# A change to a kernel

A Trainium2 kernel in raw Bass. Each change is traced through the code before it is run; then its result is given, and at the end why.

## The inputs

From the reference program:

~~~python
D_MODEL = 1024
BATCH = 1
SEQ = 1024
DEPTH = 1
DEC_BATCH = 1
DEC_SEQ = 32
PAST_LEN = 512
CHUNK = 64
N_HEADS = 16
N_KV_HEADS = 4
HEAD_DIM = 64
GROUP = N_HEADS // N_KV_HEADS
ROT_DIM = HEAD_DIM // 4
ROPE_THETA = 500000.0
WINDOW = 128
WIN_CHUNKS = WINDOW // CHUNK
ATTN_SCALE = HEAD_DIM ** -0.5
LRU_WIDTH = D_MODEL
LRU_BLOCKS = 16
LRU_BLOCK_DIM = LRU_WIDTH // LRU_BLOCKS
LRU_C = 8.0
CONV_W = 4
D_FF = -(-8 * D_MODEL // (3 * 256)) * 256
Q_W = N_HEADS * HEAD_DIM
KV_W = N_KV_HEADS * HEAD_DIM
N_IN = Q_W + 2 * KV_W + 2 * LRU_WIDTH + 2 * D_MODEL
IN_SPLITS = (Q_W, Q_W + KV_W, Q_W + 2 * KV_W, Q_W + 2 * KV_W + LRU_WIDTH, Q_W + 2 * KV_W + 2 * LRU_WIDTH)
RMS_EPS = 1e-6
NEG_INF = -1e30
kernel_name = "hybrid_swa_sink_rglru_streaming_step"
_drawn_inputs = setup_inputs
def setup_inputs(seed: int = 0) -> dict:
    key = jax.random.key(seed)
    ks = jax.random.split(key, 26)
    f32 = jnp.float32
    nrm = lambda k, shape, s: jax.random.normal(k, shape, f32) * s
    u = jax.random.uniform(ks[16], (DEPTH, LRU_WIDTH), f32, minval=0.9, maxval=0.999)
    base = u ** (1.0 / LRU_C)
    lru_lambda = jnp.log(base) - jnp.log1p(-base)
    return {
        "x_prompt": nrm(ks[0], (BATCH, SEQ, D_MODEL), 1.0),
        "x_sample": nrm(ks[1], (DEC_BATCH, DEC_SEQ, D_MODEL), 1.0),
        "cache_k": nrm(ks[2], (DEPTH, DEC_BATCH, WINDOW, N_KV_HEADS, HEAD_DIM), 1.0),
        "cache_v": nrm(ks[3], (DEPTH, DEC_BATCH, WINDOW, N_KV_HEADS, HEAD_DIM), 1.0),
        "state_conv": nrm(ks[4], (DEPTH, DEC_BATCH, CONV_W - 1, LRU_WIDTH), 1.0),
        "state_lru": nrm(ks[5], (DEPTH, DEC_BATCH, LRU_WIDTH), 0.5),
        "attn_norm": 1.0 + nrm(ks[6], (DEPTH, D_MODEL), 0.05),
        "w_in": nrm(ks[7], (DEPTH, D_MODEL, N_IN), D_MODEL ** -0.5),
        "q_norm": 1.0 + nrm(ks[8], (DEPTH, HEAD_DIM), 0.05),
        "k_norm": 1.0 + nrm(ks[9], (DEPTH, HEAD_DIM), 0.05),
        "sinks": nrm(ks[10], (DEPTH, N_HEADS), 0.5),
        "conv_w": nrm(ks[11], (DEPTH, CONV_W, LRU_WIDTH), CONV_W ** -0.5),
        "conv_b": nrm(ks[12], (DEPTH, LRU_WIDTH), 0.01),
        "w_rg": nrm(ks[13], (DEPTH, LRU_BLOCKS, LRU_BLOCK_DIM, LRU_BLOCK_DIM), LRU_BLOCK_DIM ** -0.5),
        "b_rg": nrm(ks[14], (DEPTH, LRU_WIDTH), 0.01),
        "w_ig": nrm(ks[15], (DEPTH, LRU_BLOCKS, LRU_BLOCK_DIM, LRU_BLOCK_DIM), LRU_BLOCK_DIM ** -0.5),
        "b_ig": nrm(ks[17], (DEPTH, LRU_WIDTH), 0.01),
        "lru_lambda": lru_lambda,
        "w_attn_out": nrm(ks[18], (DEPTH, Q_W, D_MODEL), Q_W ** -0.5),
        "w_lru_out": nrm(ks[19], (DEPTH, LRU_WIDTH, D_MODEL), LRU_WIDTH ** -0.5),
        "w_o": nrm(ks[20], (DEPTH, D_MODEL, D_MODEL), D_MODEL ** -0.5),
        "ffn_norm": 1.0 + nrm(ks[21], (DEPTH, D_MODEL), 0.05),
        "w_gate_up": nrm(ks[22], (DEPTH, D_MODEL, 2 * D_FF), D_MODEL ** -0.5),
        "w_down": nrm(ks[23], (DEPTH, D_FF, D_MODEL), D_FF ** -0.5),
    }
def setup_inputs(seed=0):
    import zlib
    import numpy as np
    out = dict(_drawn_inputs(seed))
    spreads = {}
    factors = {'q_norm': 8.0, 'sinks': 64.0, 'b_rg': 23.002, 'b_ig': 8.0}
    for name, (base, spread) in spreads.items():
        noise = np.random.default_rng([zlib.crc32(name.encode()), seed]).standard_normal(out[name].shape)
        drawn = base * np.exp(spread * noise) if base else spread * noise
        out[name] = __import__('jax').numpy.asarray(drawn.astype(out[name].dtype))
    for name, factor in factors.items():
        out[name] = (out[name] * factor).astype(out[name].dtype)
    return out
~~~

## The kernel

This version passes the check below. Parts that the changes do not touch are left out, as marked.

~~~python
import math
from contextlib import ExitStack
import numpy as np
import concourse.bass as bass
from concourse import mybir
D = 1024
SEQ, DEC = 1024, 32
T = SEQ + DEC
PAST = 512
CHUNK, WINDOW, HD, KVH = 64, 128, 64, 4
ROT, THETA = HD // 4, 500000.0
FF = 2816
# ... lines 13 to 15 left out
NB = 3
# ... lines 17 to 41 left out
class Count:
# ... lines 43 to 46 left out
    def enter(self, reg, first, per):
        self.entry, self.first, self.per, self.reg = self.at, first, per, reg
        self.at -= per * first
    def leave(self, trips):
        assert self.at == self.entry - self.per * self.first + self.per, "the loop's body advances by `per`"
# ... lines 52 to 56 left out
        self.bank, self.before, self.after, self.unit, self.done = bank, before, after, unit, done
class Plan:
# ... lines 59 to 76 left out
    def loop(self, reg, first, jobs, units):
        for u in self.uses[:self.banks]:
            u.enter(reg, first, jobs // self.banks)
        self.jobs.enter(reg, first, jobs - units)
        self.units.enter(reg, first, units)
# ... lines 82 to 89 left out
A_UNIT, B_UNIT, Q_UNIT = (46, 47, 50, 53, 56, 59, 62, 65), 38, (36, 48, 54, 60)
EARLY = [(8 * _g - 2 if _g else 0) + u for _g in range(GROUPS) for u in range(L_FRONT)] + [30, 31, 34, 35, 36, 37]
for _g in range(GROUPS):
    EARLY += [A_UNIT[2 * _g], B_UNIT + 2 * _g, B_UNIT + 2 * _g + 1, A_UNIT[2 * _g + 1]]
    EARLY += [Q_UNIT[_g + 1], Q_UNIT[_g + 1] + 1] if _g < GROUPS - 1 else []
EARLY_N = len(EARLY)
WLO_UNITS, WAO_UNITS = (12, 20, 28, 32), (51, 57, 63, 66)
WO_UNIT, FF_UNIT = 68, 68 + KC
HALF = T // 2
QB = HALF // 2
KQ = 4
SLOTS = 4
PRODUCTS = 7
F_TILES = FF // P
LRU_OUT, ATTN_OUT, OUT, GATE_UP, DOWN = 0, 1, 2, 3, 4
DOWN_ROWS = (4, 4, 3)
PHASES = DOWN + len(DOWN_ROWS)
PAIRS = (KC // 2, KC // 2, KC // 2, F_TILES) + (KC // 2,) * len(DOWN_ROWS)
PHASE_FIRST = tuple(sum(PAIRS[:t]) for t in range(PHASES + 1))
N_PAIRS = PHASE_FIRST[PHASES]
# ... lines 110 to 120 stand in the diff
def phase_of(p):
    return max(t for t in range(PHASES) if PHASE_FIRST[t] <= p)
def by_rows(t):
    return t in (LRU_OUT, ATTN_OUT) or t >= DOWN
def chunks_of(t):
    return DOWN_ROWS[t - DOWN] if t >= DOWN else KQ
def products_of(p):
    return len(PLAIN_ORDER) if p == PLAIN else PRODUCTS
def in_fp32(p, r):
    t = phase_of(p)
    return p == PLAIN or p == X_FIRST[t] and r in FP32[t]
SPLIT = [(p, r) for p in range(N_PAIRS) for r in range(products_of(p)) if not in_fp32(p, r)]
SPLIT_AT = {pr: i for i, pr in enumerate(SPLIT)}
ENDED = [sum(2 * products_of(q) for q in range(p)) for p in range(N_PAIRS + 1)]
SPLITS = [sum(q < p for q, _ in SPLIT) for p in range(N_PAIRS + 1)]
def ended(p, r, n=1):
# ... lines 137 to 144 stand in the diff
    return t in (LRU_OUT, ATTN_OUT, PHASES - 1)
def loads(p):
    return 16 * sum(1 + two_loads(phase_of(q)) for q in range(p % 2, p + 1, 2))
def res_loads(p):
    def bufs(q):
        t = phase_of(q)
        return {LRU_OUT: (q % 2,), ATTN_OUT: (0, 1), OUT: (0,), GATE_UP: ()}.get(t, ((q - PHASE_FIRST[DOWN]) % 2,))
    return {b: 16 * sum(b in bufs(q) for q in range(p + 1)) for b in bufs(p)}
def w_high_after():
    at = {(0, 3): SPLIT[:SLOTS]}
    for s in range(SLOTS, len(SPLIT)):
        p, r = SPLIT[s - SLOTS]
        made, k = SPLIT[s]
        first = made - 1
        if first in X_FIRST[1:]:
            if k in (1, 2, 3):
                p, r = first, k + 2
            elif k == 0 and first == X_FIRST[GATE_UP]:
                p, r = first, 0
        at.setdefault((p, r), []).append(SPLIT[s])
    return at
def x_high_after():
    at = {(0, 0): [(LRU_OUT, 2)], (0, 1): [(LRU_OUT, 4), (LRU_OUT, 5)], (0, 2): [(LRU_OUT, 3)], (0, 4): [(LRU_OUT, 6)]}
    for t in range(1, PHASES):
        f = X_FIRST[t]
        if t == GATE_UP:
            order = {(f, 0): (5, 2), (f, 1): (3,), (f, 2): (4,), (f, 4): (6,)}
        elif t == OUT:
# ... lines 173 to 181 left out
def build(nc, small_in, x_in, cs_in, w_in, kc_in, vc_in, y_out, kp_out, vp_out, ks_out, vs_out, tail_out):
# ... lines 183 to 195 left out
    with ctx:
        def tensor(stack, name, shape, dt=f32):
            return stack.enter_context(nc.sbuf_tensor(name, shape, dt))
        def sem(name):
            return ctx.enter_context(nc.semaphore(name))
# ... lines 201 to 252 left out
        wsh, wsl, xh, xl = [], [], [], []
# ... lines 254 to 256 left out
        def x_slot(k):
            xh.append(tensor(ctx, f"xh{k}", [P, KQ, HALF], f32r))
            xl.append(tensor(ctx, f"xl{k}", [P, KQ, HALF], f32r))
# ... lines 260 to 267 left out
        for k in range(4, PRODUCTS):
            x_slot(k)
        bank = [ctx.enter_context(nc.psum_tensor(f"bank{i}", [P, 512], f32)) for i in range(8)]
# ... lines 271 to 279 left out
        def quarter(t, r, c):
            nc_ = chunks_of(t)
            return acc[:, r * nc_:(r + 1) * nc_, toks(c)]
        def t2_of(t):
            return fifth if t == LRU_OUT else quarter(t, 0, 1)
        def x_part(t, k):
            if k in (2, 6):
                return t2_of(t)
            return quarter(t, *{0: (0, 0), 1: (0, 1), 3: (0, 0), 4: (1, 0), 5: (1, 1)}[k])
        def w_quarter(p, m, k):
# ... lines 290 to 293 left out
            return rows[:, 0:chunks_of(phase_of(p)), m, k, :]
        def w_sum_of(p, i):
            return wsum[:, i, 0:chunks_of(phase_of(p)) * P].rearrange("p (c n) -> p c n", n=P)
# ... lines 297 to 299 left out
        def w_slot(slots, p, r):
            return slots[SPLIT_AT[p, r] % SLOTS][:, 0:chunks_of(phase_of(p)) * P].rearrange("p (c n) -> p c n", n=P)
# ... lines 302 to 318 left out
        x32_done, xh_done, xl_done, xlp_done = sem("x_normed"), sem("x_high"), sem("x_low"), sem("x_low_pool")
        zero_done = sem("sums_zeroed")
        vg_done, pad_done, conv_done, tail_done = sem("lru_vectors"), sem("conv_pads"), sem("conv_taps"), sem("tails")
        xch_done, xcl_done, a_done, tau_done = sem("conv_high"), sem("conv_low"), sem("lru_a"), sem("lru_tau")
        ix_done, aa_done, msq_done, mult_done = sem("lru_gated_x"), sem("lru_a_squared"), sem("lru_mult_squared"), sem("lru_mult")
        one_done, b_done, h_done, prod_done = sem("lru_first_mult"), sem("lru_b"), sem("lru_h"), sem("lru_product")
        v_stored, kv_stored, cs_loaded = [sem(f"v_stored{i}") for i in range(2)], sem("kv_stored"), sem("rope_loaded")
        ss_done, rot_done, std_done = sem("qk_sumsq"), sem("qk_rotated"), sem("qk_std")
        rot_used, t1_done, rsum_done, rrec_done, rope_done = (
            sem("rope_sin"), sem("rope_cos"), sem("rope_sum"), sem("qk_rstd"), sem("rope_done"))
        k_stored = [sem(f"k_stored{i}") for i in range(2)]
        mb_stored, merged, gated_done = [sem(f"mb_stored{i}") for i in range(2)], sem("merged"), sem("attn_gated")
        kvg_loaded, kz_done = sem("kv_group_loaded"), sem("key_zeros")
        snk_done = sem("sinks_done")
        s_done, t_done, o_done = sem("scores_done"), sem("probs_transposed"), sem("attended")
        mx_done, nm0_done, nm_done = sem("row_max"), sem("neg_max"), sem("sink_less_max")
        exp_done, den_done, rc_done, p_done = sem("exp_done"), sem("denominator"), sem("denominator_inverse"), sem("probs_done")
        pt_done, ot_done = sem("probs_t_copied"), sem("o_copied")
        ot_stored = [sem(f"o_stored{i}") for i in range(2)]
        t_stored = [sem(f"gates_stored{i}") for i in range(NB)]
# ... lines 339 to 345 stand in the diff
        v_done, x1_stored, acc_copied = sem("residual_added"), sem("x1_stored"), sem("first_rows_copied")
        wg_done, plain_done, plain_silu = sem("weights_scaled"), sem("plain_scaled"), sem("plain_silu")
        x1sq_done, ssum_done = sem("x1_squared"), sem("x1_sumsq")
        ssall_done, std2_done, rstd2_done, n2_done = sem("x1_sumsq_all"), sem("x1_std"), sem("x1_rstd"), sem("n2_done")
        silu_done, h0_done, h1_done = sem("silu_done"), sem("hidden_first_half"), sem("hidden_second_half")
        h_stored, part_stored = [sem(f"hidden_stored{i}") for i in range(2)], [sem(f"part_stored{i}") for i in range(2)]
        stored = sem("outputs_stored")
        block = ctx.enter_context(nc.Block())
        def wait(eng, s, value):
            if isinstance(value, int):
                if value > 0:
                    eng.wait_ge(s, value)
            else:
                v = eng.to_reg(value) if eng is nc.gpsimd else eng.snap(value)
                eng.wait_ge(small_in_s, 32)
                eng.wait_ge(s, v)
        @block.gpsimd
        def _(pool):
            def split(i, u, first):
                wait(pool, raw_loaded[u], 16 * i + 16)
                if not first:
                    wait(pool, unit_done, 2 * i + u - 1)
                for half in range(2):
# ... lines 369 to 371 left out
                    nc.gpsimd.tensor_tensor(wl[:, u, c], wraw[:, u, c], wh[:, u, c].bitcast(f32), ALU.subtract)\
# ... lines 373 to 375 left out
            for i in range(KC * NB):
                c, n = i % KC, i // KC
                if c % 4:
                    pool.wait_ge(xh_done, i + 1)
                    nc.gpsimd.tensor_tensor(actl[:, c, blk(n)], x32[:, c % 4, :], acth[:, c, blk(n)].bitcast(f32),
                                            ALU.subtract).then_inc(xlp_done, 1)
# ... lines 382 to 384 left out
            def w_sum(p, i):
                q = p - 1 - (p - 1 == PLAIN)
                if i == 0:
                    pool.wait_ge(praw_in[p % 2], loads(p))
                    if p == 0:
                        pool.wait_ge(unit_done, EARLY_N)
                    elif in_fp32(q, 1):
                        pool.wait_ge(mm_done, ended(q, 1))
                    a, b, op = w_quarter(p, 1, 0), w_quarter(p, 1, 1), ALU.add
                elif i == 1:
                    pool.wait_ge(wsum_done, 4 * nth(p) + 1)
                    if p and in_fp32(q, 5):
                        pool.wait_ge(mm_done, ended(q, 5))
                    elif p:
                        pool.wait_ge(wlo_done, SPLIT_AT[q, 5] + 1)
                    a, b, op = w_sum_of(p, 0), w_quarter(p, 0, 0), ALU.subtract
                elif i == 2:
                    pool.wait_ge(wsum_done, 4 * nth(p) + 1)
                    a, b, op = w_quarter(p, 0, 0), w_quarter(p, 1, 0), ALU.subtract
                else:
                    if in_fp32(p, 2):
                        pool.wait_ge(mm_done, ended(p, 2))
                    else:
                        pool.wait_ge(wlo_done, SPLIT_AT[p, 2] + 1)
                    a, b, op = w_quarter(p, 0, 1), w_sum_of(p, 1), ALU.subtract
                dst = (w_sum_of(p, 0), w_sum_of(p, 1), w_quarter(p, 1, 0), w_sum_of(p, 1))[i]
                nc.gpsimd.tensor_tensor(dst, a, b, op).then_inc(wsum_done, 1)
            def w_low(p, r):
# ... lines 413 to 443 stand in the diff
            def mm(*args, **kw):
                return nc.tensor.matmul(*args, **kw)
            def weights(ahead=0, half=0):
                wait(pe, split_done, 4 * plan.units.value(ahead) + 2 * half + 2)
            def products(out, lhs, rhs, cols, first, last):
                mm(out, lhs[0], rhs[0][cols], start=first, stop=False)
                mm(out, lhs[0], rhs[1][cols], start=False, stop=False)
                return mm(out, lhs[1], rhs[0][cols], start=False, stop=last)
            def dense_block(slot, n, rh, rl, each=None, ahead=0, before=None):
                job = plan.take(last=n == NB - 1)
                wait(pe, free[job.bank], job.before)
                out = bank[job.bank][:, 0:BW]
                for k in range(KC):
                    if n == 0 and k % 4 == 0:
                        weights(ahead, k // 4)
                    if before:
                        before(n, k)
                    w = slice(k * P, (k + 1) * P)
                    for lhs, rhs in ((wh, rh), (wh, rl), (wl, rh)):
                        i = mm(out, lhs[:, slot, w], rhs[:, k, blk(n)], start=k == 0 and rhs is rh and lhs is wh,
# ... lines 464 to 483 left out
            def lru_front(g, first):
                if first:
# ... lines 486 to 534 left out
            def qk(base, late=None, attended=None):
                for i in range(2):
                    for n in range(NB):
# ... lines 538 to 541 left out
                        if late:
                            qk_aux(*late)
                        late = (base, NB * i + n, job.bank, job.after)
                return late
            late = qk(0)
            late = qk(6, late)
# ... lines 548 to 582 left out
            def group(g, late):
                done = [0, 0]
                def each():
                    done[0] += 1
                    if done[0] == 9:
                        qk_aux(*late)
                    if done[1] < ASLOTS and done[0] == step_mm(done[1]):
                        if done[1] == 0:
                            wait(pe, rope_done, 6 * g + 12)
                            wait(pe, kvg_loaded, KVG_DMAS * (g + 1))
                            wait(pe, kz_done, 2)
                        attention_step(g, done[1])
                        done[1] += 1
                for i in range(4):
                    dense(i % 2, acth, actl, each)
                assert done[1] == ASLOTS and done[0] == SIDE_MM
                return qk(6 * g + 12, attended=AU * (g + 1)) if g < GROUPS - 1 else None
            for b in (RING_A, RING_A + 1):
                pe.wait_ge(free[b], plan.uses[b].value())
            plan.ring(RING_A)
# ... lines 603 to 612 stand in the diff
                elif t == LRU_OUT:
                    pe.wait_ge(prod_done, KC)
                elif t == OUT:
                    pe.wait_ge(merged, MERGED_LRU + {0: 8, 4: 16, 5: 15}[k])
                elif t == GATE_UP:
                    pe.wait_ge(n2_done, {0: 8, 4: 16, 5: 12}[k])
                else:
                    pe.wait_ge(xs_in, X_LOADED[t])
            def w_ready(p, r):
                if r in (1, 2, 3, 5):
                    pe.wait_ge(wsum_done, 4 * nth(p) + {1: 1, 2: 2, 3: 3, 5: 4}[r])
                else:
                    pe.wait_ge(praw_in[p % 2], loads(p))
            def bank_free(p, r, n):
                if p == PLAIN + 1:
                    pe.wait_ge(plain_done, (3, 1, 5, 7)[r] + n)
                elif p:
                    pe.wait_ge((c11_done, c12_done, u2_done, c21_done)[r], 2 * nth(p) - 1 + n)
            def pair(p):
                t = phase_of(p)
                for r in range(PRODUCTS):
# ... lines 634 to 637 left out
                    else:
                        pe.wait_ge(wlo_done, SPLIT_AT[p, r] + 1)
                        if p == X_FIRST[t] + (r in FP32[t]):
                            low_done(t, r)
                    for n in range(2):
# ... lines 643 to 648 left out
                        if plain:
                            w, xs = w_part(p, r), x_part(t, r)
                            parts = [(w[:, k, :], xs[:, k, x]) for k in range(chunks_of(t))]
                        else:
                            j = SPLIT_AT[p, r] % SLOTS
                            parts = [(a[j][:, k * P:(k + 1) * P], b[r][:, k, x]) for k in range(chunks_of(t))
                                     for a, b in ((wsh, xh), (wsh, xl), (wsl, xh))]
# ... lines 656 to 658 left out
            def sumsq2(h):
                if h == 0:
                    pe.wait_ge(ssum_done, 8 * PAIRS[OUT])
# ... lines 662 to 666 left out
            def plain_pair(p):
                last = 2 * PLAIN
                pe.wait_ge(wg_done, KC)
                for r, (kh, m, h) in enumerate(PLAIN_ORDER):
# ... lines 671 to 673 left out
                    elif r == 1:
                        sumsq2(0)
                        pe.wait_ge(c12_done, last)
                    elif r == 2:
                        sumsq2(1)
                        pe.wait_ge(c11_done, last)
                    elif r == 3:
# ... lines 681 to 699 left out
        def _(act):
# ... lines 701 to 735 left out
            def lru_front(g, first):
                for i, n in blocks(first):
                    if n == 0:
                        if not first:
                            wait(act, msq_done, 2 * g + i - 1)
                        elif i == 0:
# ... lines 742 to 756 left out
                for i in range(2):
                    if not first:
# ... lines 759 to 930 left out
                    act.wait_ge(mm_done, ended(*SPLIT[s - SLOTS]))
                if r in (1, 2, 3, 5):
                    act.wait_ge(wsum_done, 4 * nth(p) + {1: 1, 2: 2, 3: 3, 5: 4}[r])
                else:
                    act.wait_ge(praw_in[p % 2], loads(p))
                f(w_slot(wsh, p, r), w_part(p, r), ACT.Copy).then_inc(whi_done, 1)
            def x_high(t, k):
                if k in (1, 2, 3, 6):
                    act.wait_ge(xsum_done, 4 * t + {1: 1, 2: 2, 3: 3, 6: 4}[k])
                elif t == LRU_OUT:
                    act.wait_ge(prod_done, KC)
                elif t == OUT:
                    act.wait_ge(acc_copied, 1)
                    act.wait_ge(merged, MERGED_LRU + {0: 8, 4: 16, 5: 15}[k])
                elif t == GATE_UP:
                    act.wait_ge(n2_done, {0: 8, 4: 16, 5: 12}[k])
                else:
                    act.wait_ge(xs_in, X_LOADED[t])
                if t:
                    act.wait_ge(mm_done, ended(PHASE_FIRST[t] - 1, k))
# ... lines 951 to 958 stand in the diff
                if t == ATTN_OUT:
                    act.wait_ge(merged, MERGED_LRU + 4)
                else:
                    act.wait_ge(c21_done, 2 * nth(p) + 2)
                splits_done(t)
                f(acc[:, 0:2, :], res[0], ACT.Copy).then_inc(acc_copied, 1)
            def x1_square(p, i, done, m, h):
                for n in range(2):
                    j = 8 * (p - PHASE_FIRST[OUT]) + 2 * i + n
                    act.wait_ge(done, 2 * nth(p) + n + 1)
                    if j >= 3:
                        act.wait_ge(ssum_done, j - 2)
                    row = res[0][:, m, :] if p == X_FIRST[OUT] else acc[:, 2 * (p - PHASE_FIRST[OUT]) + m, :]
                    f(x1sq[:, j % 3, :], row[:, piece(h, n)], ACT.Square).then_inc(x1sq_done, 1)
            def evict(p, r):
                t, fp = phase_of(p), p - PLAIN
                if r == 0:
                    par = fp % 2 if t == GATE_UP else 0
                    for n in range(2):
                        act.wait_ge(mm_done, ended(p, 0, n))
                        if t == GATE_UP and fp >= 2:
                            act.wait_ge(h_stored[par], 32 * (fp // 2))
                        elif p == PHASE_FIRST[DOWN]:
                            act.wait_ge(h_stored[0], 32 * (F_TILES // 2))
                        elif t == LRU_OUT and p:
                            act.wait_ge(merged, 3 * p)
                        elif t in (ATTN_OUT, OUT):
                            act.wait_ge(merged, MERGED_LRU + min(4 * (p - PHASE_FIRST[ATTN_OUT]), 4 * PAIRS[ATTN_OUT]))
                        f(u2(par, n), bank[BANKS[0][n]][:, 0:QB], ACT.Copy, scale=0.5 if t == OUT else 1.0)\
                            .then_inc(s1_done, 1)
                if t == OUT and r >= 3:
                    x1_square(p, r - 3, (c22_done, c11_done, c12_done, c21_done)[r - 3],
                              (1, 0, 0, 1)[r - 3], (1, 0, 1, 0)[r - 3])
                if t == GATE_UP and r == 4:
# ... lines 993 to 996 left out
                if t == GATE_UP and r == 5:
# ... lines 998 to 1005 left out
            def plain_evict():
# ... lines 1007 to 1010 left out
                for h in (1, 0):
# ... lines 1012 to 1014 left out
                    if h:
                        x_high(GATE_UP, 0)
                        x_high(GATE_UP, 1)
            w_after, x_after = w_high_after(), x_high_after()
            act.wait_ge(unit_done, EARLY_N)
            x_high(LRU_OUT, 0)
            x_high(LRU_OUT, 1)
# ... lines 1022 to 1026 left out
            for p in range(N_PAIRS):
# ... lines 1028 to 1030 left out
                for r in range(PRODUCTS):
# ... lines 1032 to 1036 left out
                    if r == 0 and p - 1 in (X_FIRST[ATTN_OUT], X_FIRST[OUT]):
# ... lines 1038 to 1041 left out
        def _(dve):
# ... lines 1043 to 1068 left out
            def x_low(i):
                dve.wait_ge(xh_done, i + 1)
                c, n = i % KC, i // KC
                V.tensor_tensor(actl[:, c, blk(n)], x32[:, c % 4, :], acth[:, c, blk(n)].bitcast(f32), ALU.subtract)\
# ... lines 1073 to 1093 left out
            def lru_front(g, first):
# ... lines 1095 to 1097 left out
                for i in range(2):
                    if not first:
# ... lines 1100 to 1102 left out
                for i, n in [(i, n) for n in range(NB) for i in range(2)] if first else [(i, n) for i in range(2) for n in range(NB)]:
                    jobs[i] = plan.take(last=n == NB - 1)
                for i in range(2):
                    wait(dve, free[jobs[i].bank], jobs[i].after)
                    wait(dve, pad_done, 4 * g + 2 * i + 2)
                    if not first:
# ... lines 1109 to 1122 left out
                    V.tensor_tensor(xcl[:, i, :], xc[:, i, :], xch[:, i, :].bitcast(f32), ALU.subtract).then_inc(xcl_done, 1)
# ... lines 1124 to 1219 left out
                    V.tensor_tensor(sm[rows, r, 2, :], sm[rows, r, 1, :], snk[rows, 1, :], ALU.add).then_inc(nm_done, 1)
                if 0 <= i - 3 < AU:
                    q, _, _ = unit_shape(i - 3)
                    wait(dve, o_done, n0 + i - 2)
                    q0 = unit_shape(i - 3)[2]
                    V.tensor_copy(ot[:, g % 2, :, q0:q0 + q].rearrange("p i (b t) -> p b i t", t=HT),
                                  aux0[:, 0:2 * q].rearrange("p (b i t) -> p b i t", i=2, t=HT)).then_inc(ot_done, 1)
            def group(g, last):
                rope_q(6 * g + 6, 5)
                V.tensor_copy(snk[:, 0, :], nsink[:, 2 * g:2 * g + 2]).then_inc(snk_done, 1)
                V.tensor_copy(snk[:, 1, :], sink[:, 2 * g:2 * g + 2]).then_inc(snk_done, 1)
                dve.wait_ge(snk_done, 2 * g + 2)
                if g >= 2:
                    dve.wait_ge(ot_stored[g % 2], 16 * (g // 2))
                for i in range(ASLOTS):
                    attention_step(g, i)
                if not last:
                    for k in range(5):
                        rope_q(6 * g + 12, k)
            def part_low(t, k):
# ... lines 1240 to 1251 stand in the diff
                    dve.wait_ge(mm_done, ended(X_FIRST[t], k))
            def x_sum(t, i):
                q = [[quarter(t, r, c) for c in range(2)] for r in range(2)]
                t2 = t2_of(t)
                if t == LRU_OUT:
                    dve.wait_ge(prod_done, KC)
                    if i == 1:
                        dve.wait_ge(rope_done, 6 + 6 * GROUPS)
                elif t == OUT:
                    if i == 0:
                        dve.wait_ge(acc_copied, 1)
                    dve.wait_ge(merged, MERGED_LRU + (8, 15, 15, 16)[i])
                elif t == GATE_UP:
                    dve.wait_ge(n2_done, (8, 12, 12, 16)[i])
                else:
                    dve.wait_ge(xs_in, X_LOADED[t])
                if i:
                    dve.wait_ge(xsum_done, 4 * t + i)
                if i == 1 and t != LRU_OUT:
                    used(t, 1)
                elif i > 1:
                    used(t, (0, 2)[i - 2])
                dst, a, b = ((q[0][1], q[0][1], q[0][0]), (t2, q[1][1], q[0][1]), (q[0][0], t2, q[0][0]), (t2, q[1][0], t2))[i]
                V.tensor_tensor(dst, a, b, ALU.subtract).then_inc(xsum_done, 1)
# ... lines 1276 to 1284 left out
                        ALU.mult, ALU.mult).then_inc(n2_done, 1)
            def plain_out(m, h, r):
                dst = (gate(h), u2(0), u4(0))[0 if m == 0 else 1 + h]
                for n in range(2):
                    dve.wait_ge(mm_done, ended(PLAIN, r, n))
                    V.tensor_tensor(dst[:, n, :], bank[PLAIN_BANKS[m, h] + n][:, 0:QB], ssum[:, piece(h, n)], ALU.mult)\
                        .then_inc(plain_done, 1)
            def plain_pair():
                for j in range(4):
                    rstd2(j)
                n2(0, 1)
                n2(0, 0)
                x_sum(GATE_UP, 0)
                plain_out(0, 1, 4)
                plain_out(1, 1, 5)
                part_low(GATE_UP, 1)
                n2(1, 1)
                x_sum(GATE_UP, 1)
                plain_out(0, 0, 6)
                plain_out(1, 0, 7)
# ... lines 1305 to 1311 stand in the diff
                V.tensor_tensor(u2(0), u2(0), gate(0), ALU.mult).then_inc(h0_done, 1)
            def add_square(j):
                h, n = ((1, 0, 1, 0)[j % 8 // 2], j % 2)
                dve.wait_ge(x1sq_done, j + 1)
                if j == 0:
# ... lines 1317 to 1324 stand in the diff
                for n in range(2):
                    q = 2 * nth(p) + n
                    dve.wait_ge(mm_done, ended(p, 2, n))
                    dve.wait_ge(s1_done, q + 1)
                    stt(u2(par, n), bank[BANKS[2][n]][:, 0:QB], scale, u2(par, n), ALU.mult, ALU.add).then_inc(u2_done, 1)
                    dve.wait_ge(u2_done, q + 1)
                    if nres:
                        dve.wait_ge(v_done, 3 * nres)
                    stt(u4(par, n), bank[BANKS[1][n]][:, 0:QB], scale, u2(par, n), ALU.mult, ALU.add).then_inc(u4_done, 1)
            def rows_in(p):
                for b, n in res_loads(p).items():
                    dve.wait_ge(res_in[b], n)
            def combine_gated(p, r):
                t = phase_of(p)
                if r == 2:
                    first_sums(p, 1.0, 0)
                    return
                b = p % 2 if t == LRU_OUT else 0
                m, h = ((1, 1), (0, 0), (0, 1), (1, 0))[r - 3]
                done = (c22_done, c11_done, c12_done, c21_done)[r - 3]
# ... lines 1345 to 1347 left out
                for n in range(2):
# ... lines 1349 to 1354 left out
                    else:
                        dst, u = ((u4(0, n), u4(0, n)), None, (u4(0, n), u2(0, n)), (u2(0, n), u2(0, n)))[r - 3]
                        if r == 5:
                            dve.wait_ge((merged, gated_done)[t], 3 * p + 1 if t == LRU_OUT else 3 * (p - PAIRS[0]) + 1)
# ... lines 1359 to 1365 left out
                if t == ATTN_OUT:
# ... lines 1367 to 1372 left out
            def combine_added(p, r):
                t = phase_of(p)
                i = p - PHASE_FIRST[OUT] if t == OUT else PAIRS[OUT] + p - PHASE_FIRST[DOWN]
                (b, loaded), = res_loads(p).items()
                scale = 0.5 if t == OUT else 1.0
# ... lines 1378 to 1387 left out
                for n in range(2):
# ... lines 1389 to 1392 left out
                    if p == X_FIRST[OUT] + 1 and r == 3:
                        x_unused(t)
                    dst = acc[:, 2 * i + m, piece(h, n)] if t == OUT and p != X_FIRST[OUT] else a
                    stt(dst, bank[BANKS[r][n]][:, 0:QB], scale, a, ALU.mult, ALU.add).then_inc(done, 1)
                if t == OUT and r >= 4:
# ... lines 1398 to 1422 left out
                    V.tensor_tensor(u4(par), u4(par), gate(1), ALU.mult).then_inc(h1_done, 1)
                    dve.wait_ge(c11_done, 2 * nth(p) + 2)
                    dve.wait_ge(c21_done, 2 * nth(p) + 2)
                    V.tensor_tensor(u2(par), u2(par), gate(0), ALU.mult).then_inc(h0_done, 1)
            def combine(p, r):
                (combine_gated, combine_gated, combine_added, combine_hidden, combine_added)[min(phase_of(p), DOWN)](p, r)
            for g in range(GROUPS):
                group(g, g == GROUPS - 1)
                if g == 0:
                    x_sum(LRU_OUT, 0)
            x_sum(LRU_OUT, 1)
            for p in range(N_PAIRS):
                if p == PLAIN:
                    plain_pair()
                    continue
                t = phase_of(p)
                first = p == X_FIRST[t]
                nxt = t + 1 if p + 1 == PHASE_FIRST[t + 1] and t + 1 not in (GATE_UP, PHASES) else None
                if p == PHASE_FIRST[OUT]:
                    V.memset(ssum, 0.0).then_inc(zero_done, 1)
# ... lines 1443 to 1454 stand in the diff
                if first:
# ... lines 1456 to 1474 stand in the diff
        @block.sync
        def _(sp):
            sp.dma_start(small1[:, :], small_in[:, 0:C_BLK]).then_inc(small_in_s, 16)
            sp.dma_start(small2[:, :], small_in[:, C_BLK:C_END]).then_inc(small_in_s, 16)
            for half in range(2):
                c4 = slice(4 * half, 4 * half + 4)
                sp.dma_start(acc[:, c4, blk(0)], x_in[:, c4, blk(0)]).then_inc((x_in_s[0], x_half_s)[half], 16)
            for u in range(2):
                sp.dma_start(wraw[:, u, :], w_in[EARLY[u]]).then_inc(raw_loaded[u], 16)
            for n in range(1, NB):
                sp.dma_start(acc[:, :, blk(n)], x_in[:, :, blk(n)]).then_inc(x_in_s[n], 16)
            for i in range(1, EARLY_N // 2):
                for u in range(2):
                    sp.wait_ge(split_done, 8 * i + 4 * u - 4)
                    sp.dma_start(wraw[:, u, :], w_in[EARLY[2 * i + u]]).then_inc(raw_loaded[u], 16)
            def load_pair(p):
                t, b = phase_of(p), p % 2
                i = p - PHASE_FIRST[t]
                if p == 0:
# ... lines 1494 to 1496 left out
                elif p == 1:
# ... lines 1498 to 1503 left out
                if not by_rows(t):
                    u = WO_UNIT + 2 * i
                    if t == GATE_UP:
                        j, c = divmod(i, 2)
                        u = FF_UNIT + (6 * j - 2 if j else 0) + 2 * c
                    sp.dma_start(praw[b][:, :].rearrange("p (u c) -> p u c", u=2),
                                 w_in[u:u + 2].rearrange("u p c -> p u c")).then_inc(praw_in[b], 16)
                    return
                c0 = i % 2 * UW // 2
                dst = praw[b][:, :].rearrange("p (i c) -> p i c", i=4)
                if t < OUT:
                    units = [u + i // 2 for u in (WLO_UNITS, WAO_UNITS)[t]]
                else:
                    units = [down_unit(sum(DOWN_ROWS[:t - DOWN]) + j, i // 2) for j in range(DOWN_ROWS[t - DOWN])]
                whole, step = len(units) - two_loads(t), units[1] - units[0]
                sp.dma_start(dst[:, 0:whole, :],
                             w_in[units[0]:units[whole - 1] + 1:step, :, c0:c0 + UW // 2].rearrange("i p c -> p i c"))\
                    .then_inc(praw_in[b], 16)
                if two_loads(t):
                    sp.dma_start(dst[:, whole, :], w_in[units[whole], :, c0:c0 + UW // 2]).then_inc(praw_in[b], 16)
# ... lines 1524 to 1531 stand in the diff
                if t == ATTN_OUT:
                    i0, n, src = 0, KC // 2, o_dram
                    for i in range(2):
                        sp.wait_ge(ot_stored[i], 32)
                else:
                    i0, n, src = sum(DOWN_ROWS[:t - DOWN]), DOWN_ROWS[t - DOWN], h_dram
                    for i in range(2):
                        sp.wait_ge(h_stored[i], 32 * (i0 + n))
                for c in range(2):
                    f0 = 2 * i0 + c
                    sp.dma_start(acc[:, c * n:(c + 1) * n, :], src[f0:f0 + 2 * n - 1:2].rearrange("i p t -> p i t"))\
                        .then_inc(xs_in, 16)
            def load_res(b, src):
                sp.dma_start(res[b], src).then_inc(res_in[b], 16)
            def at_lru_out(p):
                if p == 0:
                    sp.wait_ge(ot_done, AU * GROUPS)
                    for i in range(2):
                        sp.wait_ge(ot_stored[i], 32)
# ... lines 1551 to 1554 left out
                if p == 1:
                    x_unused(LRU_OUT)
                    load_res(1, tiles(tb_dram, 1))
                    load_x(ATTN_OUT)
                store_mb(p - 1)
                if p + 1 < PHASE_FIRST[ATTN_OUT]:
# ... lines 1561 to 1566 left out
            def at_attn_out(p):
                i = p - PHASE_FIRST[ATTN_OUT]
# ... lines 1569 to 1578 left out
            def store_x1(p):
                i = p - PHASE_FIRST[OUT]
                sp.wait_ge(c21_done, 2 * nth(p) + 2)
                sp.dma_start(tiles(x1_dram, i), res[0] if i == 0 else acc[:, 2 * i:2 * i + 2, :]).then_inc(x1_stored, 16)
            def at_out(p):
                i = p - PHASE_FIRST[OUT]
                if i == 0:
                    sp.wait_ge(merged, MERGED_LRU + 4 * PAIRS[ATTN_OUT])
# ... lines 1587 to 1598 left out
            def at_down(p):
                i = p - PHASE_FIRST[DOWN]
                if i == 0:
                    for b in range(2):
                        sp.wait_ge(h_stored[b], 32 * (F_TILES // 2))
                    sp.wait_ge(x1_stored, 16 * PAIRS[OUT])
# ... lines 1605 to 1610 left out
                sp.dma_start(tiles(y_out if p - 1 >= PHASE_FIRST[PHASES - 1] else x1_dram, k), res[b])\
# ... lines 1612 to 1617 left out
            for p in range(N_PAIRS):
# ... lines 1619 to 1621 left out
                elif PLAIN < p <= PHASE_FIRST[DOWN]:
                    store_hidden(fp - 1)
                if t != GATE_UP:
                    (at_lru_out, at_attn_out, at_out, None, at_down)[min(t, DOWN)](p)
                if p + 2 < N_PAIRS:
                    load_pair(p + 2)
                if fp == 12:
                    load_x(DOWN)
                if DOWN <= t < PHASES - 1 and p == PHASE_FIRST[t] + 1:
                    load_x(t + 1)
            last = N_PAIRS - 1
            b = (last - PHASE_FIRST[DOWN]) % 2
# ... lines 1634 to 1637 left out
            for i in range(2):
                n = N_PAIRS - 1 - PHASE_FIRST[DOWN]
# ... lines 1640 to 1647 left out
            sp.wait_ge(x1_stored, 16 * PAIRS[OUT])
# ... lines 1649 to 1745 left out
~~~

## The check

Each version is built for the chip and then run in the instruction-level simulator with its race detector on. The run must end, and the outputs must be finite and agree with the reference within bounds. A version can fail by a data race, a semaphore race, a deadlock, NaN or inf, wrong values, a read of memory that it has not written, or a refusal by the build. The simulator fills memory that was never written with NaN and refuses most reads of bytes that still belong to an earlier tile.

## Change 1, to the kernel above

~~~diff
--- before.py
+++ after.py
@@ -110,11 +110,10 @@
 PLAIN = PHASE_FIRST[GATE_UP]
 PLAIN_ORDER = ((0, 0, 0), (0, 0, 1), (0, 1, 1), (0, 1, 0), (1, 0, 1), (1, 1, 1), (1, 0, 0), (1, 1, 0))
 PLAIN_BANKS = {(0, 0): 2, (1, 1): 0, (0, 1): 4, (1, 0): 6}
-FP32 = ((0, 1, 2, 3, 4, 5, 6),) + ((2, 3, 4, 5, 6),) * (PHASES - 1)
+FP32 = ((0, 1, 2, 3, 4, 5, 6), (2, 3, 4, 5, 6), (2, 3, 4, 5, 6), (0, 2, 3, 4, 5, 6)) + ((2, 3, 4, 5, 6),) * 3
 X_FIRST = tuple(f + (f == PLAIN) for f in PHASE_FIRST[:PHASES])
 BANKS = ((0, 1), (4, 5), (2, 3), (6, 7), (0, 1), (4, 5), (6, 7))
-POOL_LOWS = ((4, 5), (4, 5), (4, 5), (0, 5, 4), (4, 5), (4, 5), (4, 5))
-DVE_LOWS = ((0, 1, 2, 3, 6), (0, 1, 2, 3, 6), (0, 1, 2, 3, 6), (1, 2, 3, 6)) + ((0, 1, 2, 3, 6),) * 3
+LOWS = ((0, 1, 2, 3, 4, 5, 6),) * 3 + ((1, 0, 2, 3, 4, 5, 6),) + ((0, 1, 2, 3, 4, 5, 6),) * 3
 HIGHS = ((0, 1, 2, 4, 5, 3, 6), (0, 1, 4, 5, 2, 3, 6), (0, 1, 2, 5, 4, 3, 6), (0, 1, 5, 2, 3, 4, 6)) + ((0, 1, 4, 5, 2, 3, 6),) * 3
 MERGED_LRU = 3 * PAIRS[LRU_OUT]
 X_LOADED = {ATTN_OUT: 32, DOWN: 64, DOWN + 1: 96, DOWN + 2: 128}
@@ -137,8 +136,8 @@
     return ENDED[p] + 2 * r + n + 1
 def nth(p):
     return p - (p > PLAIN)
-def nth_low(lows, t, k):
-    return sum(len(lows[u]) for u in range(t)) + lows[t].index(k) + 1
+def nth_low(t, k):
+    return PRODUCTS * t + LOWS[t].index(k) + 1
 def nth_high(t, k):
     return PRODUCTS * t + HIGHS[t].index(k) + 1
 def two_loads(t):
@@ -339,7 +338,7 @@
         praw_in = [sem(f"pair_weights_loaded{i}") for i in range(2)]
         wsum_done, whi_done, wlo_done = sem("weight_sums"), sem("weight_high"), sem("weight_low")
         mm_done, xsum_done, xhi_done = sem("product_done"), sem("x_sums"), sem("x_part_high")
-        plow_done, dlow_done, xs_in = sem("x_part_low_pool"), sem("x_part_low_dve"), sem("hidden_loaded")
+        xlo_done, xs_in = sem("x_part_low"), sem("hidden_loaded")
         s1_done, u2_done, u4_done = sem("first_product_copied"), sem("u2_done"), sem("u4_done")
         c11_done, c12_done, c21_done, c22_done = sem("c11_done"), sem("c12_done"), sem("c21_done"), sem("c22_done")
         res_in = [sem(f"rows_loaded{i}") for i in range(2)]
@@ -413,31 +412,20 @@
                 pool.wait_ge(whi_done, SPLIT_AT[p, r] + 1)
                 nc.gpsimd.tensor_tensor(w_slot(wsl, p, r), w_part(p, r), w_slot(wsh, p, r).bitcast(f32), ALU.subtract)\
                     .then_inc(wlo_done, 1)
-            def part_low(t, k):
-                pool.wait_ge(xhi_done, nth_high(t, k))
-                n = chunks_of(t)
-                for c in range(n):
-                    i = nc.gpsimd.tensor_tensor(xl[k][:, c, :], x_part(t, k)[:, c, :], xh[k][:, c, :].bitcast(f32), ALU.subtract)
-                i.then_inc(plow_done, 1)
             for p in range(N_PAIRS):
                 if p == PLAIN:
                     continue
                 t = phase_of(p)
                 for r in range(PRODUCTS):
-                    if r == 2 and p == X_FIRST[GATE_UP]:
-                        part_low(t, 0)
-                    if r in (0, 1, 2):
+                    late = p == X_FIRST[t] + 1 and r == 1
+                    if r in (0, 1, 2) and not late:
                         w_sum(p, r)
-                    if r == 3 and p == X_FIRST[t] and t in (ATTN_OUT, DOWN, DOWN + 1, DOWN + 2):
-                        part_low(t, 4)
                     if r == 4:
                         w_sum(p, 3)
-                        if p == X_FIRST[t]:
-                            for k in POOL_LOWS[t][-2:]:
-                                if k == 5 or t in (LRU_OUT, OUT, GATE_UP):
-                                    part_low(t, k)
                     if not in_fp32(p, r):
                         w_low(p, r)
+                    if late:
+                        w_sum(p, r)
         @block.tensor
         def _(pe):
             plan = Plan(job_done, unit_done)
@@ -603,10 +591,7 @@
             for g in range(GROUPS):
                 late = group(g, late)
             def low_done(t, k):
-                if k in POOL_LOWS[t]:
-                    pe.wait_ge(plow_done, nth_low(POOL_LOWS, t, k))
-                else:
-                    pe.wait_ge(dlow_done, nth_low(DVE_LOWS, t, k))
+                pe.wait_ge(xlo_done, nth_low(t, k))
             def x_ready(t, k):
                 if k in (1, 2, 3, 6):
                     pe.wait_ge(xsum_done, 4 * t + {1: 1, 2: 2, 3: 3, 6: 4}[k])
@@ -951,8 +936,7 @@
                 n = chunks_of(t)
                 f(xh[k][:, 0:n, :], x_part(t, k), ACT.Copy).then_inc(xhi_done, 1)
             def splits_done(t):
-                act.wait_ge(plow_done, nth_low(POOL_LOWS, t, POOL_LOWS[t][-1]))
-                act.wait_ge(dlow_done, nth_low(DVE_LOWS, t, DVE_LOWS[t][-1]))
+                act.wait_ge(xlo_done, nth_low(t, LOWS[t][-1]))
                 act.wait_ge(mm_done, ended(X_FIRST[t], PRODUCTS - 1))
             def copy_back(p):
                 t = phase_of(p)
@@ -1240,12 +1224,9 @@
                 dve.wait_ge(xhi_done, nth_high(t, k))
                 n = chunks_of(t)
                 V.tensor_tensor(xl[k][:, 0:n, :], x_part(t, k), xh[k][:, 0:n, :].bitcast(f32), ALU.subtract)\
-                    .then_inc(dlow_done, 1)
+                    .then_inc(xlo_done, 1)
             def low_done(t, k):
-                if k in POOL_LOWS[t]:
-                    dve.wait_ge(plow_done, nth_low(POOL_LOWS, t, k))
-                else:
-                    dve.wait_ge(dlow_done, nth_low(DVE_LOWS, t, k))
+                dve.wait_ge(xlo_done, nth_low(t, k))
             def used(t, k):
                 low_done(t, k)
                 if k in FP32[t]:
@@ -1305,7 +1286,6 @@
                 dve.wait_ge(plain_silu, 2)
                 dve.wait_ge(plain_done, 4)
                 V.tensor_tensor(u4(0), u4(0), gate(1), ALU.mult).then_inc(h1_done, 1)
-                x_sum(GATE_UP, 2)
                 n2(1, 0)
                 dve.wait_ge(plain_silu, 4)
                 dve.wait_ge(plain_done, 8)
@@ -1317,8 +1297,7 @@
                     dve.wait_ge(zero_done, 1)
                 V.tensor_tensor(ssum[:, piece(h, n)], ssum[:, piece(h, n)], x1sq[:, j % 3, :], ALU.add).then_inc(ssum_done, 1)
             def x_unused(t):
-                for k in (POOL_LOWS[t][-1], DVE_LOWS[t][-1]):
-                    low_done(t, k)
+                low_done(t, LOWS[t][-1])
                 dve.wait_ge(mm_done, ended(X_FIRST[t], PRODUCTS - 1))
             def first_sums(p, scale, nres):
                 par = (p - PLAIN) % 2 if phase_of(p) == GATE_UP else 0
@@ -1443,12 +1422,18 @@
                 if nxt:
                     x_sum(nxt, 0)
                     part_low(nxt, 0)
+                second = p == X_FIRST[t] + 1
                 if first and t == LRU_OUT:
                     part_low(t, 0)
                     x_sum(t, 2)
                     part_low(t, 1)
                 elif first:
+                    if t == GATE_UP:
+                        part_low(t, 0)
+                        x_sum(t, 2)
                     part_low(t, 2)
+                elif second:
+                    part_low(t, 6 if t in (ATTN_OUT, OUT) else 5)
                 combine(p, 2)
                 if nxt:
                     part_low(nxt, 1)
@@ -1456,19 +1441,23 @@
                     if t == LRU_OUT:
                         part_low(t, 2)
                     x_sum(t, 3)
+                elif second and t not in (ATTN_OUT, OUT):
+                    part_low(t, 6)
                 combine(p, 3)
                 if nxt and nxt != OUT:
                     x_sum(nxt, 1)
                 if first:
                     part_low(t, 3)
                 combine(p, 4)
+                if first and t in (ATTN_OUT, OUT):
+                    part_low(t, 4)
                 combine(p, 5)
                 if nxt == OUT:
                     x_sum(nxt, 1)
                 elif nxt:
                     x_sum(nxt, 2)
                 if first:
-                    part_low(t, 6)
+                    part_low(t, 5 if t in (ATTN_OUT, OUT) else 4)
                 combine(p, 6)
                 if nxt == OUT:
                     x_sum(nxt, 2)
@@ -1524,8 +1513,7 @@
             def tiles(x, m):
                 return x[2 * m:2 * m + 2].rearrange("m p t -> p m t")
             def x_unused(t):
-                sp.wait_ge(plow_done, nth_low(POOL_LOWS, t, POOL_LOWS[t][-1]))
-                sp.wait_ge(dlow_done, nth_low(DVE_LOWS, t, DVE_LOWS[t][-1]))
+                sp.wait_ge(xlo_done, nth_low(t, LOWS[t][-1]))
                 sp.wait_ge(mm_done, ended(X_FIRST[t], PRODUCTS - 1))
             def load_x(t):
                 x_unused(t - 1)
~~~

### Trace

1. The hunks in order.
- Constants: `FP32` gains product 0 for GATE_UP; `POOL_LOWS` and `DVE_LOWS` become `LOWS`.
- `nth_low(t, k)` is now `7*t + index + 1`.
- `plow_done` and `dlow_done` become `xlo_done`.
- Pool: `part_low` is removed. In each second pair `w_sum(p, 1)` goes after `w_low(p, 1)`.
- PE, Act, DVE and SP waits on the lows move to `xlo_done`.
- DVE: `part_low` increments `xlo_done`. `x_sum(GATE_UP, 2)` leaves `plain_pair` for pair 13. Calls for parts 0, 4, 5 and 6 are placed in the first or second pair of a phase.

2. Constants. `PAIRS` = (4,4,4,22,4,4,4), so `PHASE_FIRST` = 0,4,8,12,34,38,42,46 and `X_FIRST` = (0,4,8,13,34,38,42). `FP32` has four entries plus three, seven phases. `LOWS` has 3+1+3.

3. Does the DVE issue `part_low` in `LOWS` order in every phase?
- LRU_OUT: pair 0 gives 0, 1, 2, 3, then 4 (the else branch before `combine(p, 6)`). Pair 1 gives 5 and 6.
- ATTN_OUT: pair 3 gives 0 and 1 through `nxt`. Pair 4 gives 2, 3, 4, 5. Pair 5 gives 6 before `combine(5, 2)`.
- OUT: pair 7 gives 0, 1; pair 8 gives 2, 3, 4, 5; pair 9 gives 6.
- GATE_UP: `plain_pair` gives 1; pair 13 gives 0, 2, 3, 4; pair 14 gives 5, 6. `LOWS[3]` is (1,0,2,3,4,5,6).
- DOWN: pair 33 gives 0, 1; pair 34 gives 2, 3, 4; pair 35 gives 5, 6. The later two phases repeat this.
All counts match, and one engine makes every increment, so no wait can be met by another producer's increment.

4. Does each `part_low` wait on a high part that comes in time? In LRU_OUT, Act makes 2 at (0,0), 4 and 5 at (0,1), 3 at (0,2), 6 at (0,4). `part_low(0, 2)` follows `combine(0, 2)`, and the others are later. In GATE_UP, 0 and 1 come in `plain_evict`; (13,0) makes 5 and 2, (13,1) makes 3, (13,2) makes 4, (13,4) makes 6. `part_low(3, 2)` waits for 25 highs, reached at (13,0). Before that Act needs `mm_done` of (13,0), `n2_done` 12 and `xsum_done` 14, all available. Part of the OUT and ATTN_OUT tables is left out; the old DVE took low 6, the last high of `HIGHS`, before `combine(p, 6)`, and parts 4 and 5 precede it in those tables.

5. Is product (13,0) in fp32 sound? PE takes x part 0 as `quarter(t, 0, 0)`. `x_sum(GATE_UP, 2)` overwrites that quarter. It calls `used(3, 0)`, which waits `xlo_done` >= 23 and, since 0 is now in `FP32[3]`, `mm_done` >= `ended(13, 0)`. That covers both halves. Can PE reach (13,0) with DVE stopped there? Its banks need `plain_done` 3 and 4, and `plain_pair` makes 8 before. Its weights need only `praw_in`, and `x_ready` gives `n2_done` 8. The DVE stop resolves.

6. PE next takes (13,1), which is split: `low_done(3, 1)` is 22, reached in `plain_pair` after OUT's 21. (13,2) needs `xsum_done` 14. (13,3) needs 15, from the moved `x_sum`, which of PE's products waits only on (13,0). Act at (13,1) needs that same 15 for `x_high(3, 3)`. No cycle. For pair 14, `p == X_FIRST[t] + (r in FP32[t])` makes r = 0 wait for low 0, as wanted.

7. The split list changes. Around the phase edge it reads (11,3),(11,4),(11,5),(11,6),(13,1),(14,0),(14,1),(14,2),(14,3). So `w_high(13, 1)` moves to Act step (11,3). It waits `wsum_done` 49, made by `w_sum(13, 0)`. Pool reaches that after `w_low(11, 6)`, whose high is made at (11,2), earlier on Act. The load of pair 13 was already needed at (11,3) by the old `w_high(13, 0)`. (14,0) goes to (13,0), and (14,1), (14,2), (14,3) to (13,3), (13,4), (13,5): order kept, and each waits on `ended(*SPLIT[s - SLOTS])`. (14,3) waits on (13,1), already run.

8. Pool reordering, pair 5. `w_low(5, 1)` waits for the high made at Act (4,3), which waits `wsum_done` 21 from `w_sum(5, 0)`. Then `w_sum(5, 1)` waits for `ended(4, 5)` and writes `wsum` row 1, whose last fp32 reader is exactly that product. `w_high(5, 2)` at (4,4) holds Act until then. Does PE (4,5) need Act beyond (4,4)? Its weights come from `w_sum(4, 3)`, and banks 4 and 5 are released by the DVE in `first_sums`. No. Pair 14 is alike with 13. The sum order is unchanged, so the `wsum_done` indices 1 to 4 hold. `w_low(5, 1)` reads `wsum` row 0, which `w_sum(5, 1)` only reads.

9. Are late lows read after their source is overwritten? OUT: `combine_added` writes `acc` from pair 9, with `x_unused` at r = 3; low 6 precedes `combine(9, 2)`. `copy_back(8)` on Act waits `xlo_done` 21. DVE must finish `combine(8, 6)` before it; the squares of pair 8 are issued on Act at r = 3 to 6, before (9,0), so Act does not hold the DVE back. ATTN_OUT has the same shape; its `acc` writes in `combine_gated` are left out, but r = 2 returns after `first_sums`, and low 6 is earlier still.

10. LRU_OUT: SP at p = 1 waits `x_unused(0)`, then loads `res[1]`, and pair 3 later. Low 6 comes after `combine(1, 2)`. Does that combine need `res[1]`? `combine_gated` with r = 2 calls `first_sums(p, 1.0, 0)` and returns, no row wait. PE (1,2) needs lows 0 to 2 and weight highs made at (0,3). Low 6 therefore lands before `combine(1, 3)` can want the rows. PE (1,5) and (1,6) wait for lows 5 and 6, which need only (1,2). It unwinds.

11. DOWN: `load_x(t + 1)` at the second pair waits low 6 and `mm_done`, so `acc` is not replaced early. The rewrite of `xl[k]` is ordered by `x_high`, which waits `ended(PHASE_FIRST[t] - 1, k)`, with `xhi_done` behind it.

12. The reuse waits for `praw` inside `load_pair` are left out. (13,0) now reads `praw[1]` directly, but (13,2) to (13,6) already did, later in PE order, so a wait that covers those covers it. The Trainium skill's TensorE page states that matmuls complete in program order.

13. Forecast: no fault stands. The riskiest access is the overwrite of `quarter(3, 0, 0)` while the fp32 product (13,0) reads it; `if k in FP32[t]:` with its `mm_done` wait closes it. The remaining risk lies in left-out placements.

Verdict before the run: it passes the check (chance of passing: 88 in 100).

### Result

The version passed the check. It also gave the right result on a Trainium2 chip.

## Why change 1 passed

A near version deadlocked:

~~~text
DeadlockException: Deadlock detected!
simulate(): machine quiescent with 9 timeline(s) still parked — deadlock:
  Core 0: ACT waits for DVE, DVE waits for SP, SP waits for ACT.
  The program has branches, so an instruction said to be still to come may never run.
  Core 0: ACT is stuck at I-14627 (EventSemaphore, just before kernel.py:948): x_part_low (Sem189) is 20 and must be >= 21. DVE I-18167 (TensorTensor, kernel.py:1226) would add 1, but comes 4 instructions after I-18162, where DVE is stuck; 28 more instructions would add to it.
[cut]
~~~

From that version to this one:

~~~diff
--- before.py
+++ after.py
@@ -1434,5 +1434,5 @@
                     part_low(t, 2)
                 elif second:
-                    part_low(t, 5)
+                    part_low(t, 6 if t in (ATTN_OUT, OUT) else 5)
                 combine(p, 2)
                 if nxt:
@@ -1442,5 +1442,5 @@
                         part_low(t, 2)
                     x_sum(t, 3)
-                elif second:
+                elif second and t not in (ATTN_OUT, OUT):
                     part_low(t, 6)
                 combine(p, 3)
@@ -1450,4 +1450,6 @@
                     part_low(t, 3)
                 combine(p, 4)
+                if first and t in (ATTN_OUT, OUT):
+                    part_low(t, 4)
                 combine(p, 5)
                 if nxt == OUT:
@@ -1456,5 +1458,5 @@
                     x_sum(nxt, 2)
                 if first:
-                    part_low(t, 4)
+                    part_low(t, 5 if t in (ATTN_OUT, OUT) else 4)
                 combine(p, 6)
                 if nxt == OUT:
~~~

The easy place to break is the second pair of OUT. In `copy_back(8)`, Act calls `splits_done(t)`, which waits for `xlo_done` 21 = 7·2 + 7, low part 6 of OUT, and only then copies `res[0]` and increments `acc_copied`.

The near version issued `part_low(t, 5)` before `combine(9, 2)` and `part_low(t, 6)` after it. Its message fits: Act is stuck with `x_part_low` at 20, needing 21, and the DVE instruction that would add 1 lies 4 instructions past the DVE's own stop. DVE waits for SP, and SP for Act. Likely DVE waits in `combine(9, 2)` for the residual rows (`res_in[0]`), whose load into `res[0]` SP holds until `acc_copied`. The message names neither semaphore, and those lines of `combine_added` and `at_out` are left out.

Here `part_low(t, 6 if t in (ATTN_OUT, OUT) else 5)` stands before `combine(p, 2)`, part 5 moves into the first pair, and part 4, already in the first pair, moves up to before `combine(p, 5)`. The `LOWS` order stays intact, and 21 is reached before DVE can stop. The deciding rule comes from code and message: an engine's in-order stream must make the increment before its own wait that depends on it.

The trace in hindsight. Step 9 came nearest: it noted the wait for 21 and that "low 6 precedes `combine(9, 2)`". It looked at `acc` and the squares, not at the Act, SP and DVE cycle over `res[0]`. Step 10 tested such a cycle only for LRU_OUT.

Step 12 is false in "(13,2) to (13,6) already did": by the destinations in `w_sum`, products 2 and 5 take `w_sum_of(p, 1)`, so only 3, 4 and 6 read `praw`. Its conclusion survives, since those come later than (13,0).

Steps 4, 9 and 12 leaned on left-out lines (high-part tables, `combine_gated`, `load_pair`). The pass settles them for the simulator, and the right result on the chip is reported separately.

To carry over. When several producers' counts merge into one in-order semaphore and work moves between pairs, check for each waiter on the last count whether the producing engine, before that increment, waits on anything that waiter releases, including through a DMA queue.
